# A change to a kernel

A Trainium2 kernel in raw Bass. Each change is traced through the code before it is run; then its result is given, and at the end why.

## The inputs

From the reference program:

~~~python
D_MODEL = 1024
BATCH = 1
SEQ = 512
DEPTH = 2
N_Q_HEADS = 8
N_KV_HEADS = 2
HEAD_DIM = 64
Q_GROUP = N_Q_HEADS // N_KV_HEADS
WINDOW = 128
BLOCK = 128
ROPE_THETA = 500000.0
ROT_DIM = HEAD_DIM // 4
ATTN_WIDTH = N_Q_HEADS * HEAD_DIM
KV_WIDTH = N_KV_HEADS * HEAD_DIM
NEG_INF = -1e30
CONV_WIDTH = D_MODEL // 2
CONV_K = 3
SSM_WIDTH = D_MODEL // 2
SSM_GROUP = 16
SSM_GROUPS = SSM_WIDTH // SSM_GROUP
SSM_STATE = 64
DT_MIN = 1e-3
DT_MAX = 1e-1
N_BRANCH = 3
GATE_WIDTH = N_BRANCH * D_MODEL
FFN_HIDDEN = -(-8 * D_MODEL // (3 * 256)) * 256
NORM_EPS = 1e-6
IN_SIZES = (ATTN_WIDTH, KV_WIDTH, KV_WIDTH, CONV_WIDTH, CONV_WIDTH, CONV_WIDTH, SSM_WIDTH, GATE_WIDTH)
IN_COLS = sum(IN_SIZES)
IN_SPLITS = tuple(int(v) for v in np.cumsum(IN_SIZES)[:-1])
DEPTH_2 = 1
V_DIM = 2 * HEAD_DIM
N_HEADS = D_MODEL // V_DIM
D_QK = 2 * N_HEADS * HEAD_DIM
D_V = N_HEADS * V_DIM
D_CONV = D_MODEL
CONV_WIDTH_2 = 31
D_FF = 4 * D_MODEL
N_BRANCH_2 = 2
N_MOD = 6
Q_BLOCK = 128
def setup_inputs(seed=0):
    out = dict(first_inputs(seed))
    for name, value in second_inputs(seed + 1).items():
        if name != "x":
            out[name + "_2"] = value
    return out
def setup_inputs(seed=0):
    import zlib
    import numpy as np
    out = dict(_drawn_inputs(seed))
    spreads = {}
    factors = {'ssm_a_re': 200.0,
     'lambda_q2_2': 8.0,
     'lambda_k2_2': 8.0,
     'b_gate': 4.754,
     'attn_sinks': 3.469,
     'ssm_a_im': 40.224,
     'ssm_b_re': 55.024,
     'ssm_b_im': 55.296,
     'ssm_c_re': 56.288,
     'ssm_c_im': 55.144,
     'ssm_log_dt': 44.096}
    for name, (base, spread) in spreads.items():
        noise = np.random.default_rng([zlib.crc32(name.encode()), seed]).standard_normal(out[name].shape)
        drawn = base * np.exp(spread * noise) if base else spread * noise
        out[name] = __import__('jax').numpy.asarray(drawn.astype(out[name].dtype))
    for name, factor in factors.items():
        out[name] = (out[name] * factor).astype(out[name].dtype)
    return out
~~~

## The kernel

This version passes the check below. Parts that the changes do not touch are left out, as marked.

~~~python
import concourse.bass as bass
from concourse import mybir
from contextlib import ExitStack, contextmanager
import itertools
import math
F32 = mybir.dt.float32
F32R = mybir.dt.float32r
ALU = mybir.AluOpType
ACT = mybir.ActivationFunctionType
AX = mybir.AxisListType
P = 128
T = 512
NB = T // P
D = 1024
KD = D // P
# ... lines 16 to 29 left out
ADA_W = 512
ADA_BLOCKS = 6 * 1024 // ADA_W
# ... lines 32 to 83 left out
def build(nc, d):
    with ExitStack() as top:
# ... lines 86 to 113 left out
        ps = top.enter_context(nc.psum_tensor("ps", [P, 8, T], F32))
# ... lines 115 to 153 left out
        before = [0]
# ... lines 155 to 206 left out
        def dve_add_squares(dve, steps, sq, before=0, turn=0):
# ... lines 208 to 212 left out
        def pe_sum(pe, sq, bank, sem_in=None, value=0, n_sq=1):
# ... lines 214 to 220 left out
        def dve_mean(dve, bank, turn, c_mean, width=NB, div=D):
# ... lines 222 to 287 left out
        def keep_busy(pe, u, out, n):
            s, turn = place(u, 0)
            pe.wait_ge(lo_done[s], turn + 1)
            for _ in range(n):
                pe.matmul(out, w_hi[:, s, 0:P], w_hi[:, s, 0:T], start=True, stop=True)
# ... lines 293 to 396 left out
        x_renewed = sem("x_renewed")
        h_scaled = sem("h_scaled")
# ... lines 399 to 415 left out
        ada_used = sem("ada_used")
# ... lines 417 to 451 left out
        def mixer1(l, loaded, rounded, following):
# ... lines 453 to 455 left out
            with ExitStack() as st:
# ... lines 457 to 506 left out
                with nc.Block(no_gpsimd_drain=True) as block:
# ... lines 508 to 558 left out
                    def _(pe):
# ... lines 560 to 651 left out
                        for gi, (name, p) in enumerate(G1):
# ... lines 653 to 685 left out
                            if l == 0 and gi == 2:
                                keep_busy(pe, START1[gi], outs[0], 11)
# ... lines 688 to 1252 left out
        def ffn1_first(l, loaded, rounded, following):
# ... lines 1254 to 1268 left out
            with ExitStack() as st:
# ... lines 1270 to 1275 left out
                ada_sums = sb(st, "ada_sums", [P, ADA_BLOCKS * ADA_W])
                c_col = sb(st, "c_col", [P, 3, 8])
                b_ada = sb(st, "b_ada", [P, 4 * ADA_BLOCKS])
# ... lines 1279 to 1281 left out
                with nc.Block(no_gpsimd_drain=True) as block:
                    @block.sync
                    def _(sp):
# ... lines 1285 to 1298 left out
                        def load_ada(block, buf):
                            if not (isinstance(block, int) and block < 2):
                                sp.wait_ge(ada_used, block - 1)
# ... lines 1302 to 1307 left out
                        sp.dma_start(c_col[:, 0, :], d["par2"][:, P2["c"][0]:P2["c"][1]]).then_inc(ada_par, 16)
                        sp.dma_start(b_ada[:, :], d["par2"][:, P2["b_ada"][0]:P2["b_ada"][1]]).then_inc(ada_par, 16)
                        load_chunk(1, ups, 0, 0, 0, ada_at=2)
                        load_ada(1, 1)
                        load_chunk(2, ups + per, 0, 2, 0)
                        with sp.Fori(0, n_rounds) as i:
                            for n in range(2):
                                load_chunk(2 * i + (peeled + n), first_u + n * per, i * turns, 2 * i + (peeled + n), (peeled + n) % 2)
                        load_chunk(last - 1, last_u - per, 0, last - 1, (last - 1) % 2)
                        for n in range(ups):
                            if n == 2:
                                load_ada(last, last % 2)
                            load_up(last, last_u + n, 0, n)
                        load_ada(last + 1, (last + 1) % 2)
                        for n in range(4):
                            load_down(last - 1 + n % 2, last_u + ups + n, 0, n // 2)
                        for n in range(SLOTS):
                            load_unit(sp, total + n, following(n))
                    @block.gpsimd
                    def _(pool):
                        for n in range(rounded, first_u):
                            if n == SLOTS:
                                pool_rsqrt(pool, 0)
                            rest_unit(pool, n)
                        with pool.Fori(0, n_rounds) as i:
                            for n in range(2 * per):
                                rest_unit(pool, first_u + n, i * turns)
                        for n in range(last_u - per, total + AHEAD):
                            rest_unit(pool, n)
                    @block.tensor
                    def _(pe):
                        h = [(h_hi[:, i, :], h_lo[:, i, :]) for i in range(KD)]
                        def go_up(c, u, turn0, i):
                            b = 2 * (i // 2)
                            if i % 2 == 0 and not (isinstance(c, int) and c == 0):
                                pe.wait_ge(up_free if i else gt_free, c)
                            k = i % 2
                            def ready(kt):
                                if isinstance(c, int) and c == 0 and i < 2 and 4 * k + kt in rest:
                                    pe.wait_ge(h_lo_done, rest.index(4 * k + kt) + 1)
                                if isinstance(c, int) and c == 1 and i < 2:
                                    pe.wait_ge(h_lo_done, len(rest) + 4 * k + kt + 1)
                            def between():
                                if isinstance(c, int) and c == 0 and i == 1:
                                    pe_spread(pe, rstd, SPREAD_BANK, rstd_done, 0)
                            multiply_unit(pe, u, [ps[:, b, :], ps[:, b + 1, :]], h[4 * k:4 * k + 4], k == 0, k == 1, turn0,
                                          ready=ready, between=between)
                        def go_down(c, u, turn0, i, parity, bank=4, start=True, stop=True, tile_done=None):
                            multiply_unit(pe, u, [ps[:, bank + o, :] for o in range(4)],
                                          [(hid_hi[:, parity, k, :], hid_lo[:, parity, k, :]) for k in range(2)],
                                          start, stop, turn0, tile_done=tile_done)
                        def chunk(c, u, turn0, parity):
                            for n in range(per):
                                if n in down_at:
                                    i = down_at.index(n)
                                    if i == 0:
                                        pe.wait_ge(hid_lo_done, c)
                                    if i or not (isinstance(c, int) and c == 1):
                                        pe.wait_ge(down_free, 2 * (c - 1) + i)
                                    go_down(c - 1, u + n, turn0, i, 1 - parity)
                                else:
                                    go_up(c, u + n, turn0, up_at.index(n))
                        for n in range(ups):
                            go_up(0, n, 0, n)
                            if n == 0:
                                pe_sum(pe, sq[:, 4:, :], SUM_BANK, square_sum, 1)
                        for c in range(1, peeled):
                            chunk(c, ups + (c - 1) * per, 0, c % 2)
                        with pe.Fori(0, n_rounds) as i:
                            for n in range(2):
                                chunk(2 * i + (peeled + n), first_u + n * per, i * turns, (peeled + n) % 2)
                        chunk(last - 1, last_u - per, 0, (last - 1) % 2)
# ... lines 1380 to 1387 stand in the diff
                        ins.then_inc(ada_parts, 1)
                        pe.wait_ge(hid_lo_done, last)
                        pe.wait_ge(gt_free, last + 1)
                        pe.wait_ge(up_free, last + 1)
                        go_down(last - 1, last_u + ups, 0, 0, (last - 1) % 2, bank=0, stop=False)
                        pe.wait_ge(ada_kept, 3)
                        for at, part in enumerate(of_parts):
                            for m in range(NB):
                                c = 16 * at + NB * m
                                ins = pe.matmul(ps[:, 7, c:c + NB], part[:, m * P:(m + 1) * P], ident[:, 0:P:32],
                                                start=True, stop=True)
                        ins.then_inc(ada_full, 1)
                        pe.wait_ge(hid_lo_done, last + 1)
                        go_down(last, last_u + ups + 1, 0, 0, last % 2, bank=0, start=False)
                        pe.wait_ge(mod_read, 1)
                        go_down(last - 1, last_u + ups + 2, 0, 1, (last - 1) % 2, bank=LAST_DOWN_BANK, stop=False)
                        go_down(last, last_u + ups + 3, 0, 1, last % 2, bank=LAST_DOWN_BANK, start=False,
                                tile_done=None)
                    @block.scalar
                    def _(act):
                        act_rest(act, rest, gain, h_hi, sq, lambda kt: act.wait_ge(x_ready, rest.index(kt) + 1))
                        for n in range(rounded, SLOTS):
                            round_unit(act, n)
                        tanh = Count(act, th_done)
                        hid = Count(act, hid_hi_done)
                        act.wait_ge(ada_par, 32)
                        act.activation(c_col[:, 1, :], c_col[:, 0, :], ACT.Tanh, scale=0.5).then_inc(ada_th, 1)
                        def gate(c, u, turn0):
                            multiplied(act, u, turn0)
                            if isinstance(c, int) and c == 0:
                                act.wait_ge(scaled, 1)
                            else:
                                act.wait_ge(gt_free, c)
                            tanh.done(act.activation(th[:, :, :], ps[:, 0:2, :], ACT.Tanh, scale=0.5))
                        def hidden(c, parity):
                            act.wait_ge(up_free, c + 1)
                            hid.done(act.activation(hid_hi[:, parity, :, :], act_in[:, :, :], ACT.Copy))
                        def chunk(c, u, turn0, parity):
                            for n in range(per):
                                round_unit(act, u + n + ahead, turn0)
                                if n == up_at[1]:
                                    gate(c, u + n, turn0)
                            hidden(c, parity)
                        act_keep_row(act, row[:, :])
                        gate(0, 1, 0)
                        round_unit(act, SLOTS)
                        multiplied(act, 2)
                        act_normed(act, range(0, 4), sq, h_hi)
                        round_unit(act, SLOTS + 1)
                        multiplied(act, 3)
                        act_normed(act, range(4, KD), sq, h_hi)
                        hidden(0, 0)
                        for c in range(1, peeled):
                            chunk(c, ups + (c - 1) * per, 0, c % 2)
                        with rounds(act, n_rounds, {tanh: 2, hid: 2}) as i:
                            for n in range(2):
                                chunk(2 * i + (peeled + n), first_u + n * per, i * turns, (peeled + n) % 2)
                        chunk(last - 1, last_u - per, 0, (last - 1) % 2)
                        for n in range(ups):
                            round_unit(act, last_u + n + ahead)
                            if n == 1:
                                gate(last, last_u + n, 0)
                        act.wait_ge(ada_parts, 1)
                        for part, bank in zip(of_parts, part_banks):
                            act.activation(part, bank, ACT.Copy).then_inc(ada_kept, 1)
                        hidden(last, last % 2)
                        for n in range(last_u + ups + ahead, total + 2):
                            round_unit(act, n)
                        act_next(act, range(4), next_gain, a_hi, [b_hi_32[:, kt, :] for kt in range(4)], lambda kt: act.wait_ge(down_free, 2 * last - 1))
                        round_unit(act, total + 2)
                    @block.vector
                    def _(dve):
# ... lines 1460 to 1468 left out
                        ada_steps, au = Count(dve, ada_step), Count(dve, ada_used)
# ... lines 1470 to 2009 left out
        def ffn2(hid, act_in, sums_w, raw_d, spare):
# ... lines 2011 to 2075 left out
                    for n in (4, 5):
                        load_down(per_down * r + n)
                for n in (2, 3):
                    load_down(per_down * mixes + n)
                out = d["out"].rearrange("(k p) t -> p k t", p=P)
                for kt in range(0, KD, 2):
                    if kt % 4 == 0:
                        sp.wait_ge(x_done_odd, kt // 4 + 1)
                    else:
                        sp.wait_ge(x_done, kt // 4 + 1)
                    sp.dma_start(out[:, kt:kt + 2, :], x[:, kt:kt + 2, :]).then_inc(out_done, 16)
                sp.wait_ge(out_done, 16 * (KD // 2))
            def gpsimd(pool):
                for n in range(AHEAD, SLOTS):
                    rest_unit(pool, n)
                for r in range(mixes):
                    for j in (M1, M4, M2, M6, M5, M7, M3):
                        p = pieces * r + j
                        pool.wait_ge(piece_hi, p + 1)
                        s = w_slot(p)
                        for q in range(2):
                            at = slice(512 * q, 512 * q + 512)
                            ins = pool.tensor_tensor(by_tile(w_lo[:, s, at]), source[j][:, 4 * q:4 * q + 4, :],
                                                     by_tile(w_hi[:, s, at].bitcast(F32)), ALU.subtract)
                        ins.then_inc(lo_pool, 1)
                pool_rsqrt(pool, 0)
                for kt in range(0, KD, 4):
                    pool.wait_ge(pair_scaled, kt // 4 + 1)
                    pool.tensor_tensor(x[:, kt:kt + 2, :], x[:, kt:kt + 2, :], sums[:, kt:kt + 2, :], ALU.add)\
                        .then_inc(x_done_odd, 1)
            def tensor(pe):
                half = [slice(0, 256), slice(256, 512)]
                low, high = range(4), range(4, 8)
                def of_h(tiles, t):
                    return [(b_hi[:, i, half[t]], b_lo[:, i, half[t]]) for i in tiles]
                def of_t(tiles, t):
                    return [(t_hi[:, i, half[t]], t_lo[:, i, half[t]]) for i in tiles]
                rhs = {M1: of_h(low, 0), M2: of_h(high, 0), M3: of_h(high, 1), M4: of_t(high, 0), M5: of_t(low, 0),
                       M6: of_t(high, 1), M7: of_t(low, 1)}
                bank = {M1: 0, M2: 0, M4: 1, M6: 2, M7: 2, M5: 3, M3: 3}
                def product(r, j):
                    p = pieces * r + j
                    pe.wait_ge(lo_pool, products * r + lo_of[j])
                    s = w_slot(p)
                    for q in range(2):
                        out = ps[:, bank[j], half[q]]
                        for i, (hi, lo) in enumerate(rhs[j]):
                            at = 512 * q + i * P
                            wh, wl = w_hi[:, s, at:at + P], w_lo[:, s, at:at + P]
                            pe.matmul(out, wh, hi, start=i == 0, stop=False)
                            pe.matmul(out, wh, lo, start=False, stop=False)
                            ins = pe.matmul(out, wl, hi, start=False, stop=i == 3)
                    ins.then_inc(piece_used, 1)
                def down(p, s, q, start, stop, first_bank=4, tile_done=None):
                    pe.wait_ge(lo_dve, down_number(p) + 1)
                    slot = w_slot(p)
                    def of(part, m):
                        b = hid[:, part, s % 2, :, q, :]
                        return b[:, 0:4:3, :] if m == 0 else b[:, 1:3, :]
                    for o in range(4):
                        out = ps[:, first_bank + o, :].rearrange("p (h t) -> p h t", h=2)
                        for m in range(2):
                            at = m * 512 + o * P
                            wh, wl = w_hi[:, slot, at:at + P], w_lo[:, slot, at:at + P]
                            pe.matmul(out, wh, of(0, m), start=start and m == 0, stop=False)
                            pe.matmul(out, wh, of(1, m), start=False, stop=False)
                            ins = pe.matmul(out, wl, of(0, m), start=False, stop=stop and m == 1)
                        if tile_done is not None and o < 3:
                            ins.then_inc(tile_done, 1)
                    ins.then_inc(piece_used, 1)
                h = [(b_hi[:, i, :], b_lo[:, i, :]) for i in range(KD)]
                for u in range(SLOTS):
# ... lines 2148 to 2153 stand in the diff
                for r in range(mixes):
                    if r == 0:
                        pe.wait_ge(th_done, 1)
                    else:
                        pe.wait_ge(mixed, 7 * (r - 1) + C11)
                    product(r, M1)
                    if r == 0:
                        pe.wait_ge(th_done, 2)
                        pe.wait_ge(t_rest, 1)
                    else:
                        pe.wait_ge(mixed, 7 * (r - 1) + C21)
                    product(r, M4)
                    pe.wait_ge(m1_kept, r + 1)
                    product(r, M2)
                    pe.wait_ge(hid_lo_done, halves_by(r))
                    if r == 0:
                        pe.wait_ge(th_done, 4)
                    else:
                        pe.wait_ge(down_free, 2 * r)
                    down(pieces * r + D0A, r, 0, True, False)
                    down(pieces * r + D0B, r, 1, False, True)
                    product(r, M6)
                    if r:
                        pe.wait_ge(mixed, 7 * (r - 1) + C12)
                    else:
                        pe.wait_ge(t_rest, 2)
                    product(r, M5)
                    pe.wait_ge(mixed, 7 * r + U2)
                    product(r, M7)
                    pe.wait_ge(down_free, 2 * r + 1)
                    down(pieces * r + D1A, r, 0, True, False)
                    pe.wait_ge(mixed, 7 * r + U5)
                    product(r, M3)
                    down(pieces * r + D1B, r, 1, False, r + 1 < mixes)
                pe.wait_ge(hid_lo_done, halves_by(mixes))
                down(tail, mixes, 0, False, False)
                down(tail + 1, mixes, 1, False, True)
                pe.wait_ge(mixed, 7 * mixes)
                down(tail + 2, mixes, 0, True, False, first_bank=0)
                down(tail + 3, mixes, 1, False, True, first_bank=0, tile_done=down_tile)
                pe.wait_ge(square_sum, 1)
                pe.wait_ge(squares, KD)
                pe_sum(pe, sq[:, 3:5, :], SUM_BANK, n_sq=2)
                pe_spread(pe, rstd, SPREAD_BANK, rstd_done, 0)
            def scalar(act):
                pieces_rounded = [0]
                def round_to(n):
                    while pieces_rounded[0] < min(n, total):
                        p = pieces_rounded[0]
                        r, j = divmod(p, pieces)
                        s = w_slot(p)
                        if p < SLOTS:
                            multiplied(act, p)
                        else:
                            act.wait_ge(piece_used, p - SLOTS + 1)
                        if p >= tail or j in (D0A, D0B, D1A, D1B):
                            n_down = down_number(p)
                            act.wait_ge(d_in[n_down % 2], 16 * (n_down // 2 + 1))
                            act.activation(w_hi[:, s, :], raw_d[:, n_down % 2, :], ACT.Copy).then_inc(piece_hi, 1)
                        else:
                            if j in (M1, M7):
                                act.wait_ge(pair_in[0], 32 * (r + 1))
                            if j in (M4, M2):
                                act.wait_ge(pair_in[1], 32 * (r + 1))
                            needs = {M5: 1, M6: 2, M7: 3, M3: 4}
                            if j in needs:
                                act.wait_ge(s_made, 4 * r + needs[j])
                            act.activation(by_tile(w_hi[:, s, :]), source[j], ACT.Copy).then_inc(piece_hi, 1)
                        pieces_rounded[0] += 1
                def hid_round(s, banks_of):
                    act.activation(hid[:, 0, s % 2, banks_of, :, :], act_in[:, banks_of, :, :], ACT.Copy)\
                        .then_inc(hid_hi_done, 1)
# ... lines 2226 to 2322 left out
                    mx.done(tt(act_in[:, 0, :, :], m1, by_half(0), ALU.add))
                    add_down(pieces * r + D0B, 0, first=r == 0)
                    dve.wait_ge(piece_used, pieces * r + M6 + 1)
                    mx.done(tt(u2, m1, by_half(2), ALU.add))
                    rest_down(pieces * r + D1A)
                    dve.wait_ge(piece_used, pieces * r + M5 + 1)
                    mx.done(tt(u5, u2, by_half(3), ALU.add))
                    dve.wait_ge(piece_used, pieces * r + M7 + 1)
                    mx.done(tt(u3, u2, by_half(2), ALU.add))
                    mx.done(tt(act_in[:, 2, :, :], u5, by_half(2), ALU.add))
                    mx.done(tt(act_in[:, 1, :, :], u3, by_half(1), ALU.add))
                    squares_of(act_in[:, 0:3, :, :])
                    rest_down(pieces * r + D1B)
                    hid_rest(r + 1, slice(0, 3), 2 * r + 2)
                    dve.wait_ge(piece_used, pieces * r + M3 + 1)
                    mx.done(tt(act_in[:, 3, :, :], u5, by_half(3), ALU.add))
                    squares_of(act_in[:, 3, :, :])
                hid_rest(mixes, slice(3, 4), halves_by(mixes))
                for n in range(per_down):
                    rest_down(tail + n)
                add_down(tail + 1, 1)
                def add_square(n):
                    dve.wait_ge(squares, n + 1)
                    (Count(dve, square_sum) if n == KD - 2 else step).done(
                        tt(sq[:, 4, :], sq[:, 4, :], sq[:, late[n], :], ALU.add))
                for n in range(1, 4):
                    add_square(n)
                added = Count(dve, tile_added)
                for kt in range(4):
                    if kt < 3:
                        dve.wait_ge(down_tile, kt + 1)
                    else:
                        dve.wait_ge(piece_used, total)
                    added.done(tt(sums[:, kt, :], sums[:, kt, :], ps[:, kt, :], ALU.add))
                    if kt:
                        add_square(kt + 3)
                dve_mean(dve, SUM_BANK, 0, cm)
                dve.wait_ge(spread, 1)
                dve.wait_ge(out_scaled, KD)
                ready, xd = Count(dve, pair_scaled), Count(dve, x_done)
                row = ps[:, SPREAD_BANK, :].unsqueeze(1).to_broadcast([P, 2, T])
                for kt in range(0, KD, 4):
                    ready.done(tt(sums[:, kt:kt + 2, :], sums[:, kt:kt + 2, :], row, ALU.mult))
                    there = ps[:, 2 * (kt // 4):2 * (kt // 4) + 2, :]
                    step.done(tt(there, sums[:, kt + 2:kt + 4, :], row, ALU.mult))
                    xd.done(tt(x[:, kt + 2:kt + 4, :], x[:, kt + 2:kt + 4, :], there, ALU.add))
            return sync, gpsimd, tensor, scalar, vector
        def order2():
            groups = []
            for p in range(4):
                groups += [("ua", p), ("ub", p)]
            for name in ("q", "k", "v", "gc", "ga", "cv", "wo"):
                groups += [(name, p) for p in range(4)]
            return groups
        G2 = order2()
        UNITS2 = 2 * len(G2)
        at2 = {g: i for i, g in enumerate(G2)}
        COL2 = {"ua": 0, "ub": D, "q": 2 * D, "k": 3 * D, "v": 4 * D, "gc": 5 * D, "ga": 6 * D}
        CONV_AT = 2
        SIDE_TAPS = 6
        FIRST_SIDE = TAPS - SIDE_TAPS
        TAP_BANK = 5
        FIRST_BANK = 4
        LN_AT = 18
        ITEMS2 = [(h, n) for h in range(HEADS2) for n in range(NB)]
        SUM_UNIT = 1.0 / T
        HALVES = 4
        N_STEPS = len(ITEMS2) + 3
        def halves_from(gi, half, values):
            return {divmod(HALVES * gi + half + n, HALVES): v for n, v in enumerate(values)}
        STEPS_AT = {at: [i] for at, i in halves_from(LN_AT + 3, 1, range(N_STEPS)).items()}
        HEADS_AT = halves_from(at2[("cv", 0)], 2, [(0, ), (1, ), (2, 3), (), (4, ), (5, 6), (7, )])
# ... lines 2395 to 2401 stand in the diff
        HEAD_BANK = [4, 6, 4, 6, 5, 7, 4, 6]
        KEEP_AT = {(LN_AT, 1): (0, SUM_BANK), (LN_AT + 1, 3): (1, SUM_BANK), (CV3 - 2, 3): (2, 4), (CV3 - 1, 3): (3, 5)}
        def mixer2(st, loaded, rounded, following):
            h_hi, h_lo = a_hi, a_lo
            q, k, gc = b_hi_32, b_lo_32, c_pair_32
            pr = sb(st, "m_pr", [P, 2, 2, T])
            pt = sb(st, "m_pt", [P, 2, T])
            par = sb(st, "m_par", [P, NP2_COLS])
            small = sb(st, "m_small", [P, 88])
            with ExitStack() as first:
                u = sb(first, "m_u", [P, KD, PAD + T])
                conv = sb(first, "m_conv", [P, KD, T])
                vtok = sb(first, "m_vtok", [P, NB, D])
            hid = sb(st, "f2_hid", [P, 2, 2, 4, 2, 256], F32R)
            act_in = sb(st, "f2_act_in", [P, 4, 2, 256])
            sums_w = sb(st, "f2_sums_w", [P, 2, UNIT])
            raw_d = sb(st, "f2_raw_d", [P, 2, UNIT])
            ga = sq = ln_tanh = u[:, :, 0:T]
            att = x
            cos_t, sin_t = pr[:, 0, 0, :], pr[:, 0, 1, :]
            rot, taps_w = pr[:, 1, 0, 0:P], pr[:, 1, 1, 0:TAPS * KD]
            tmp, lambdas = pt[:, 0, :], pt[:, 1, 0:4 * HD]
            glu_a, glu_b = q[:, 0:2, :], q[:, 2:4, :]
            gain1, gain_post, neg_lam, head_gain, lam_t = (small[:, 0:8], small[:, 8:16], small[:, 16:17],
                                                           small[:, 17:18], small[:, 18:22])
            stat = [small[:, 24 + 16 * b:40 + 16 * b] for b in range(2)]
            in_range = small[:, 56:88]
            picks, x_squares = small[:, 56:59], lam_t
            strip_picks = small[:, 60:62]
            weights = vtok[:, 0, 0:32 * KD].rearrange("p (k m) -> p k m", k=KD)
            kept, first_row = pt[:, 0, :], pt[:, 1, :]
            y_weighted = k[:, 2, :]
            ON_POOL = (5, 6, 7)
            MEANS_BANK, FIRST_ROW, SECOND_ROW = 5, SPREAD_BANK, 4
            scaled_in = [ps[:, b, :] for b in (5, 7, 2, 3)]
            first_sums, limits, floors = ([u[:, 2 * i + r, T:T + 16] for r in range(2)] for i in range(3))
            def sum_at(i):
                hd, n = ITEMS2[i]
                at = 4 * n + hd % 4
                return first_sums[hd // 4][:, at:at + 1]
            of_parts = [sq[:, 7, :], sq[:, 0, :], k[:, 0, :], k[:, 1, :]]
            tap_sum, tap_prod = gc[:, 4, :], [gc[:, 5 + m, :] for m in range(3)]
            half_w = pr[:, 1, 1, 256:256 + SIDE_TAPS * KD]
            def pcol(name, i=0, w=1):
                return par[:, P2[name][0] + i:P2[name][0] + i + w]
            def banks(gi):
                return ps[:, 2 * (gi % 2):2 * (gi % 2) + 2, :]
            def full(eng, gi):
                multiplied(eng, 2 * gi + 1)
            def emptied(eng, gi):
                assert not at2[("v", 0)] <= gi < at2[("v", 2)]
                eng.wait_ge(acc_free[gi % 2], gi // 2 + 1 + (2 if gi >= at2[("v", 2)] else 0))
            def v_emptied(eng, p, pair):
                eng.wait_ge(acc_free[pair], at2[("v", 0)] // 2 + p)
            def sync(sp):
                sp.dma_start(par[:, :], d["par2"][:, 0:NP2_COLS]).then_inc(small_in, 16)
                for t, n in ((taps_w, "conv_w"), (lambdas, "lambdas")):
                    sp.dma_start(t, d["par2"][:, P2[n][0]:P2[n][1]]).then_inc(small_in, 16)
                for t, n in ((rot, "rot2"), (cos_t, "cos2"), (sin_t, "sin2")):
                    sp.dma_start(t, d["const"][:, CONST[n][0]:CONST[n][1]]).then_inc(small_in, 16)
                def group(gi):
                    name, p = G2[gi]
                    w = {"cv": d["conv_w_out2"], "wo": d["w_o2"]}.get(name, d["w_in2"])
                    c = COL2.get(name, 0) + 256 * p
                    for i in range(2):
                        if 2 * gi + i >= loaded:
                            load_unit(sp, 2 * gi + i, w[512 * i:512 * i + 512, c:c + 256])
                for gi in range(len(G2)):
                    group(gi)
                    if gi == 3:
                        sp.wait_ge(x_scaled, KD)
                        sp.dma_start(spill, x[:, :, :].rearrange("p k t -> p (k t)")).then_inc(spilled, 16)
# ... lines 2474 to 2477 left out
                for n in range(SLOTS):
                    load_unit(sp, UNITS2 + n, following(n))
            def gpsimd(pool):
                pool_steps, roped = Count(pool, pool_step), Count(pool, rope_done)
                summed = Count(pool, tap_summed)
                for un in range(UNITS2 + AHEAD):
# ... lines 2484 to 2507 left out
                    if un == 2 * (LN_AT + 3) + 1:
# ... lines 2509 to 2535 left out
            def tensor(pe):
                keep_busy(pe, 0, banks(0)[:, 0, :], 4)
# ... lines 2538 to 2542 left out
                keep_busy(pe, 0, banks(0)[:, 0, :], 6)
                pe_spread(pe, rstd[:, NB:2 * NB], SPREAD_BANK, rstd_done, 0)
                keep_busy(pe, 0, banks(0)[:, 0, :], 9)
# ... lines 2546 to 2651 left out
                            strip(2, one, ga[:, 0, :], True, False)
                            strip(3, one, y_weighted, True, True)
                        ins = strip(2, gain_post[:, t:t + 1].to_broadcast([P, 32]), ga[:, t, :], False, t == 7)
                    ins.then_inc(parts, 1)
                for gi, (name, p) in enumerate(G2):
                    if gi >= 2 and name != "v":
                        emptied(pe, gi - 2)
                    outs = [banks(gi)[:, 0, :], banks(gi)[:, 1, :]]
                    for half in range(HALVES):
                        if (gi, half) == (LN_AT, 0):
                            pe.wait_ge(conv_done, 16)
                            pe.wait_ge(rope_sin, 16)
                            sum_parts(conv, range(KD), SUM_BANK)
                        if (gi, half) == (LN_AT, 2):
                            pe.wait_ge(part_kept, 1)
                            pe.matmul(ps[:, SPREAD_BANK, :], pick.to_broadcast([P, P]), of_parts[0], start=True, stop=True)\
                                .then_inc(spread, 1)
                        if (gi, half) == (LN_AT + 1, 2):
                            pe.wait_ge(squares, KD)
                            sum_parts(sq, range(KD), SUM_BANK)
                        if (gi, half) == (LN_AT + 2, 0):
                            pe.wait_ge(part_kept, 2)
                            for n in range(NB):
                                ins = pe.matmul(ps[:, SUM_BANK, n:n + 1], of_parts[1][:, n * P:(n + 1) * P], pick,
                                                start=True, stop=True)
                            ins.then_inc(sums_done, 1)
                        if (gi, half) == (LN_AT + 2, 1):
                            pe_spread(pe, rstd, SUM_BANK, rstd_done, 1)
                        i, o = half // 2, half % 2
                        for s in STEPS_AT.get((gi, half), []):
                            slot(s)
                        if (gi, half) == (CV3 - 2, 2):
                            head_parts(0, 4)
                        if (gi, half) == (CV3 - 1, 0):
                            head_columns(0, 6)
                        if (gi, half) == (CV3 - 1, 2):
                            head_parts(1, 5)
                        if (gi, half) == (CV3, 0):
                            head_columns(1, 7)
                        for hd in SPREADS_AT.get((gi, half), []):
                            spread_head(hd)
                        def ready(kt):
                            if gi == 0:
                                pe.wait_ge(h_lo_done, 4 * i + kt + 1)
                            if name == "cv" and p == 0:
                                pe.wait_ge(prod_lo, 4 * i + kt + 1)
                            if name == "wo" and p == 0:
                                pe.wait_ge(prod_lo, 8 + 4 * i + kt + 1)
                        if name == "v":
                            v_half(gi, half)
                            continue
                        multiply_unit(pe, 2 * gi + i, outs, h[4 * i:4 * i + 4], i == 0, i == 1, only=o, ready=ready,
                                      tile_done=first_tile if name == "wo" and p == 3 and half == 2 else None)
                    if gi == 0:
                        pe.wait_ge(first_root, 1)
                        for n in range(NB):
                            ins = pe.matmul(ps[:, FIRST_BANK, n * P:(n + 1) * P],
                                            rstd[:, n:n + 1].to_broadcast([P, P]), ident[:, :], start=True, stop=True)
                        ins.then_inc(first_spread, 1)
                    if 9 <= gi <= 16:
                        src = (q if gi < 13 else k)[:, 2 * ((gi - 9) % 4):2 * ((gi - 9) % 4) + 2, :]
                        emptied(pe, gi - 1)
                        if gi > 9:
                            pe.wait_ge(rope_sin, 2 * (gi - 9))
                        for o in range(2):
                            ins = pe.matmul(ps[:, 6 + o, :], rot, src[:, o, :], start=True, stop=True)
                        ins.then_inc(c7_full, 1)
                wo_sums()
                emptied(pe, len(G2) - 2)
                keep_busy(pe, UNITS2, ps[:, 0, :], 2)
                pe.wait_ge(part_kept, 5)
                for n in range(NB):
                    ins = pe.matmul(ps[:, MEANS_BANK, 3 * n:3 * n + 3], kept[:, n * P:(n + 1) * P], picks, start=True, stop=True)
# ... lines 2725 to 2730 stand in the diff
                step = Count(act, act_step)
                ahead = [rounded]
                def prefetch(n):
                    while ahead[0] < min(n, UNITS2 + AHEAD):
                        round_unit(act, ahead[0])
                        ahead[0] += 1
                prefetch(SLOTS)
                for kt in range(KD):
                    act.wait_ge(normed, kt + 1)
                    act.activation(h_hi[:, kt, :], sq[:, kt, :], ACT.Identity, bias=mod[:, kt:kt + 1])\
                        .then_inc(h_hi_done, 1)
                pa = Count(act, par_act)
                act.wait_ge(par_dve, 1)
                pa.done(act.activation(lam_t[:, 2:4], lam_t[:, 0:2], ACT.Exp))
                def exps(i):
                    hd, n = ITEMS2[i]
                    w = (n + 1) * P
                    act.wait_ge(s_max, i + 1)
                    if i >= 2:
                        act.wait_ge(pt_full, i - 1)
                    for c in range(2):
                        ed.done(act.activation(pr[:, i % 2, c, 0:w], ps[:, 4 + c, 0:w], ACT.Exp,
                                               bias=stat[i % 2][:, 2 + c:3 + c],
                                               accum_out=stat[i % 2][:, 5:6] if c else sum_at(i)))
                def pt_copy(i):
                    hd, n = ITEMS2[i]
                    w = (n + 1) * P
                    act.wait_ge(pt_full, i + 1)
                    act.activation(pt[:, i % 2, 0:w], ps[:, 6, 0:w], ACT.Copy).then_inc(pt_done, 1)
                def o_copy(i):
                    hd, n = ITEMS2[i]
                    act.wait_ge(o_full, i + 1)
                    if i == 0:
                        act.wait_ge(spilled, 16)
                    act.activation(att[:, hd, n * P:(n + 1) * P], ps[:, 7, 0:P], ACT.Copy, scale=SUM_UNIT)\
                        .then_inc(o_hi, 1)
                ed, lt = Count(act, exps_done), Count(act, ln_th)
                n_prod = [0]
                def take_v(p, pair):
                    act.activation(vtok[:, 2 * pair:2 * pair + 2, 256 * p:256 * p + 256], ps[:, 2 * pair:2 * pair + 2, 0:256],
                                   ACT.Copy).then_inc(acc_free[pair], 1)
                def prod_round(dst, src, scale):
                    n_prod[0] += 1
                    act.wait_ge(prod_ready, n_prod[0])
                    act.activation(dst, src, ACT.Copy, scale=scale).then_inc(prod_hi, 1)
                for gi, (name, p) in enumerate(G2):
                    two = slice(2 * p, 2 * p + 2)
                    done = acc_free[gi % 2]
                    def slot(i):
                        if 2 <= i < len(ITEMS2) + 2:
                            pt_copy(i - 2)
                        if 3 <= i:
                            o_copy(i - 3)
                        for kt in PRODUCTS_AT.get((gi, half), []):
                            multiplied(act, 2 * at2[("ga", 3)] + kt // 4)
                            prod_round(h_hi[:, kt, :], conv[:, kt, :], 0.5)
                        if i < len(ITEMS2):
                            exps(i)
                    tap_half = gi - CONV_AT
                    if 0 <= tap_half < 2 * KD:
                        kt = tap_half // 2
                        act.wait_ge(glu_done, kt // 2 + 1)
                        act.wait_ge(half_w_done, 1)
                        if tap_half:
                            act.wait_ge(tap_summed, 5 * (tap_half // 2) + 2 * (tap_half % 2))
                        for m in range(3):
                            j = 3 * (tap_half % 2) + m
                            w = half_w[:, KD * j + kt:KD * j + kt + 1]
                            src = u[:, kt, FIRST_SIDE + j:FIRST_SIDE + j + T]
                            bias = pcol("conv_b", kt) if j == 0 else 0.0
                            act.activation(tap_prod[m], src, ACT.Identity, scale=w, bias=bias).then_inc(tap_made, 1)
                    if gi == LN_AT + 1:
# ... lines 2803 to 2878 left out
                round_unit(act, UNITS2 + AHEAD)
# ... lines 2880 to 2892 left out
            def vector(dve):
# ... lines 2894 to 3020 left out
                for gi, (name, p) in enumerate(G2):
# ... lines 3022 to 3025 left out
                    if gi == LN_AT:
# ... lines 3027 to 3029 left out
                    if gi == LN_AT + 2:
# ... lines 3031 to 3038 left out
                    for half in range(HALVES):
# ... lines 3040 to 3048 left out
                        for kt in GATED_AT.get((gi, half), []):
# ... lines 3050 to 3183 left out
        with ExitStack() as st:
            mixer, room = mixer2(st, SLOTS, AHEAD, first_of_ffn2)
            ffn = ffn2(*room)
            units_m, units_f = before[0], before[0] + UNITS2
# ... lines 3188 to 3305 left out
~~~

## The check

Each version is built for the chip and then run in the instruction-level simulator with its race detector on. The run must end, and the outputs must be finite and agree with the reference within bounds. A version can fail by a data race, a semaphore race, a deadlock, NaN or inf, wrong values, a read of memory that it has not written, or a refusal by the build. The simulator fills memory that was never written with NaN and refuses most reads of bytes that still belong to an earlier tile.

## Change 1, to the kernel above

~~~diff
--- before.py
+++ after.py
@@ -1380,8 +1380,10 @@
                         for n in range(ups):
                             go_up(last, last_u + n, 0, n)
                         pe.wait_ge(down_free, 2 * (last - 1))
-                        pe.wait_ge(ada_used, ADA_BLOCKS)
+                        pe.wait_ge(ada_used, ADA_BLOCKS - 1)
                         for b in range(ADA_BLOCKS):
+                            if b == ADA_BLOCKS - 1:
+                                pe.wait_ge(ada_used, ADA_BLOCKS)
                             g = slice(32 * (b % 4), 32 * (b % 4) + 32)
                             ins = pe.matmul(ps[g, 4 + b // 4, :], ones[:, 0:1].to_broadcast([P, 32]),
                                             ada_sums[:, b * T:(b + 1) * T], start=True, stop=True)
@@ -2148,6 +2150,8 @@
                     q, k = divmod(u, 2)
                     def ready(kt):
                         if q == 0:
+                            if (k, kt) in ((0, 1), (0, 2)):
+                                keep_busy(pe, 0, ps[:, 1, :], 3)
                             pe.wait_ge(h_made, 4 * k + kt + 1)
                     multiply_unit(pe, u, [ps[:, 4 * q, :], ps[:, 4 * q + 1, :]], h[4 * k:4 * k + 4], k == 0, k == 1,
                                   ready=ready)
@@ -2395,7 +2399,7 @@
         CV_TAKEN_AT = {(at2[("cv", p + 1)], 1): at2[("cv", p)] for p in range(2)}
         CENTRED_AT = halves_from(LN_AT + 2, 1, [range(n, n + 2) for n in range(0, KD, 2)])
         TANH_AT = halves_from(LN_AT + 2, 2, [range(n, n + 2) for n in range(0, KD, 2)])
-        GATED_AT = halves_from(LN_AT + 2, 3, [range(n, n + 2) for n in range(0, KD, 2)])
+        GATED_AT = halves_from(LN_AT + 3, 1, [range(n, n + 2) for n in range(0, KD, 2)])
         PRODUCTS_AT = halves_from(at2[("ga", 3)], 2, [range(n, n + 2) for n in range(0, KD, 2)])
         CV3 = at2[("cv", 3)]
         SPREADS_AT = {(CV3 - 1, 3): range(0, 2), (CV3, 0): range(2, 4), (CV3, 3): range(4, 8)}
@@ -2725,6 +2729,7 @@
                 ins.then_inc(sums_done, 1)
                 keep_busy(pe, UNITS2, ps[:, 0, :], 5)
                 pe_spread(pe, rstd[:, 0:NB], FIRST_ROW, rstd_done, 4)
+                keep_busy(pe, UNITS2, ps[:, 0, :], 3)
                 pe_spread(pe, rstd[:, NB:2 * NB], SECOND_ROW, rstd_done, 5)
                 keep_busy(pe, UNITS2, ps[:, 0, :], 10)
             def scalar(act):
~~~

### Trace

1. Hunks in order.
 - `ffn1_first`, tensor: the wait `ada_used >= ADA_BLOCKS` becomes `ADA_BLOCKS - 1`, with the full wait before the last matmul. It touches `ada_sums` and PSUM banks 4 to 6.
 - `ffn2`, tensor: `ready` gains `keep_busy(pe, 0, ps[:, 1, :], 3)` at q 0, k 0, kt 1 and 2. It touches bank 1, weight unit 0 and `lo_done`.
 - `GATED_AT` starts at `(LN_AT + 3, 1)` instead of `(LN_AT + 2, 3)`. It moves vector work.
 - `mixer2`, tensor end: three more filler matmuls into bank 0.

2. Hunk 1, counts. `ADA_BLOCKS` is 6144 // 512 = 12. Blocks 0 to 10 are now read after `ada_used >= 11`, and block 11 after 12. Does count n mean that blocks 0 to n-1 are summed? `load_ada` waits `sp.wait_ge(ada_used, block - 1)`: block 2 waits for 1, which frees block 0's buffer, and block 11 waits for 10. So there is one increment per block, in block order. The old wait at 12 covered the write of block 11's sum, so an increment follows its own block's sum. The per-block vector lines are left out, but they form a uniform count.

3. Hunk 1, banks. b 0 to 3 write bank 4, b 4 to 7 bank 5, b 8 to 11 bank 6, each in quadrant b % 4. The late matmul, b = 11, writes bank 6 quadrant 3. The Trainium skill's PSUM page puts the clear by `first_mm` at bank × written quadrant, so blocks 8 to 10 survive. `ada_parts` is raised on `ins` after the loop, still the last matmul, and matmuls complete in program order per the TensorE page. The scalar engine still waits `ada_parts >= 1`. No wait for a new event is added, so no cycle appears. This closes.

4. Hunk 2, weights. `keep_busy` waits `lo_done[s] >= turn + 1` for unit 0 and reads `w_hi[:, s, 0:128]` and `w_hi[:, s, 0:512]`. It is called inside unit 0's own multiplication, before that unit can be reported used, so the slot is not refilled. The operands are those of the existing fillers.

5. Hunk 2, bank 1. The outputs are `ps[:, 0, :]` and `ps[:, 1, :]` for q = 0. Is a partial sum in bank 1 when the filler, with `start=True`, overwrites it? That depends on `multiply_unit`, whose body is left out. If tiles are the outer loop, at kt 1 and 2 of tile 0 only bank 0 is accumulating, and bank 1 is later begun with `start=True` from `k == 0`. If kt is outer, or if `ready` runs again for tile 1, bank 1 loses terms.

6. Printed evidence on the loop. The callers pass `only=o`, `between=between`, and `tile_done=first_tile` with `half == 2`; the sibling `down` loops `for o in range(4)` outermost and raises `tile_done` per tile. A per-tile signal and a "between" hook fit a tile-outer loop. Whether `ready` is repeated for tile 1 is not printed; the waits alone would be harmless twice, so this stays an open risk.

7. Bank 1, earlier readers. Group 34 (`wo`, p 2) used banks 0 and 1, and `emptied(pe, len(G2) - 2)` waits for them. Group 35 uses banks 2 and 3. The tail uses `scaled_in` banks 5, 7, 2, 3 and rows in `SPREAD_BANK` and 4. The filler also stands after `h_made >= 1`. No printed reader of bank 1 remains.

8. Hunk 3, schedule. `halves_from` gives old places (20,3), (21,0), (21,1), (21,2), new (21,1), (21,2), (21,3), (22,0). `TANH_AT` covers (20,2) to (21,1), so each gate still comes after its tanh. The consumer `PRODUCTS_AT` starts at `("ga", 3)`, group 27, half 2. `ln_tanh` shares bytes with `ga`, whose groups start at 24. Both lie later than (22,0).

9. Hunk 3, neighbours. Steps begin at (21,1), so `exps(0)` writes `pr`, and `pt_copy(0)` at (21,3) writes `pt[:, 0, :]`, which is also `tmp`. Does a gate use `tmp`? The vector lines are left out. The scale 0.5 in `prod_round` fits a gate done in place on `conv`. The pool block at `un == 43` is left out too; nothing printed shows it waiting for a gate.

10. Hunk 4. Bank 0 receives fillers on both sides already, after `emptied(pe, len(G2) - 2)`. The rows go to other banks, and unit `UNITS2` is not yet consumed. It closes.

11. Weighing. No printed line yields a certain fault. The riskiest new access is the filler into bank 1 during unit 0. A tile-outer `multiply_unit` would have bank 1 restarted by `k == 0`, but its unprinted body must also call `ready` only for the first tile. A hidden scratch or wait around the moved gates comes second. The forecast is a pass.

Verdict before the run: it passes the check (chance of passing: 70 in 100).

### Result

The version passed the check.

## Why change 1 passed

A near version failed with a data race:

~~~text
PsumBankConflict: PSUM bank conflict (core 0): DVE READ(ps) and the earlier PE WRITE(ps) both use PSUM bank 4, partitions 0-31, and nothing orders them: the earlier instruction is PE instruction #10600 and engine DVE is only synchronized with PE instructions through #10584.
Prior Instruction I-18253 :  PE Matmult out=[dt.float32@ps_set+2048:[[4096, 128], [1, 512]]] in=[dt.float32r@sb_w_hi_set+2048:[[4096, 128], [1, 512]], dt.float32r@sb_w_hi_set+2048:[[4096, 128], [1, 128]]] start_tensor_calc=True stop_tensor_calc=True tile_size=(128, 128) tile_position=(0, 0) 
[cut]
~~~

From that version to this one:

~~~diff
--- before.py
+++ after.py
@@ -2152,5 +2152,5 @@
                         if q == 0:
                             if (k, kt) in ((0, 1), (0, 2)):
-                                keep_busy(pe, 2, ps[:, 4, :], 3)
+                                keep_busy(pe, 0, ps[:, 1, :], 3)
                             pe.wait_ge(h_made, 4 * k + kt + 1)
                     multiply_unit(pe, u, [ps[:, 4 * q, :], ps[:, 4 * q + 1, :]], h[4 * k:4 * k + 4], k == 0, k == 1,
~~~

The easiest place to break was the new filler in `ready` of `ffn2`. `keep_busy` writes a whole 512-column bank with `start=True` while the vector engine may still be reading the last rows of `mixer2`.

The near version wrote `keep_busy(pe, 2, ps[:, 4, :], 3)`. The message's `ps_set+2048` is bank 4, at 512 columns a bank, and `sb_w_hi_set+2048` fits unit 2's weights, so the PE write is that filler. The message does not print the DVE reader; likely it is the scaling that reads `SECOND_ROW`, which is 4, filled by `pe_spread(pe, rstd[:, NB:2 * NB], SECOND_ROW, rstd_done, 5)`. The wait `h_made >= 1`, before kt 1's filler, covers only the first h tile.

Here the filler goes to `ps[:, 1, :]`. Bank 1 last held `wo` group 34, and `emptied(pe, len(G2) - 2)` waits until it is read; the printed tail rows and `scaled_in` use other banks. If the left-out `multiply_unit` goes tile by tile, as the pass suggests, unit 0's second tile starts bank 1 afresh, since `start` is `k == 0`. The deciding rule, from the message and the Trainium skill's PSUM page: two engines on one bank and quadrant must be ordered, whichever bytes they use.

For the other hunks, the twelfth `ada_used` wait precedes block 11's matmul, and `GATED_AT` still follows `TANH_AT` and precedes `PRODUCTS_AT`.

On a chip. No chip run of this version is shown, and a pass in the simulator leaves that open.

The trace in hindsight. The forecast was right. Step 7 decided it: it placed the tail's rows in "`SPREAD_BANK` and 4" and freed banks 0 and 1 through `emptied`, the difference that the near version shows. 

Steps 4, 5 and 6 rested on the left-out body of `multiply_unit`. The pass settles the doubt about bank 1 for the simulator. Steps 2 and 9 rested on left-out vector lines; the run shows no fault from the `ada_used` increments or from the moved gates' scratch. Step 7 did not say that `h_made` covers one tile only, which is why a bank still read for later tiles is unsafe.

To carry over. When filler matmuls are added inside the first product of a phase, check that the target bank's last readers are ordered before them; a wait on the first tile made does not free a row bank that later tiles may still read. Check also that no partial sum is open in that bank.
